# A change to a kernel

A Trainium2 kernel in raw Bass. Each change is traced through the code before it is run; then its result is given, and at the end why.

## The inputs

From the reference program:

~~~python
D_MODEL = 1024
BATCH = 1
SEQ = 256
DEPTH = 1
N_META = 16
BLOCK = 128
PAD_FRONT = BLOCK - N_META
N_HEADS = 8
QK_NOPE = 64
QK_ROPE = 32
V_DIM = 64
Q_LORA = 256
KV_LORA = 128
ROPE_THETA = 10000.0
ATTN_SCALE = (QK_NOPE + QK_ROPE) ** -0.5
ATTN_WIDTH = N_HEADS * V_DIM
CONV_DIM = 512
CONV_GROUPS = 8
CONV_W = 3
MIX_WIDTH = ATTN_WIDTH + CONV_DIM
IN_COLS = Q_LORA + KV_LORA + QK_ROPE + 3 * CONV_DIM
SPLITS = [Q_LORA, Q_LORA + KV_LORA, Q_LORA + KV_LORA + QK_ROPE,
          Q_LORA + KV_LORA + QK_ROPE + CONV_DIM, Q_LORA + KV_LORA + QK_ROPE + 2 * CONV_DIM]
N_GROUPS = 4
EXPERTS_PER_GROUP = 8
N_EXPERTS = N_GROUPS * EXPERTS_PER_GROUP
TOP_K = 2
D_FF = 256
EPS = 1e-6
NEG_INF = -1e30
POOL_WIDTH = 512
POOL_WINDOWS = (2, 4, 8, 16)
N_POOL_GROUPS = len(POOL_WINDOWS)
POOL_GROUP = POOL_WIDTH // N_POOL_GROUPS
N_Q_HEADS = 8
N_KV_HEADS = 2
HEAD_DIM = 64
Q_GROUP = N_Q_HEADS // N_KV_HEADS
Q_WIDTH = N_Q_HEADS * HEAD_DIM
KV_WIDTH = N_KV_HEADS * HEAD_DIM
def setup_inputs(seed=0):
    out = dict(first_inputs(seed))
    for name, value in second_inputs(seed + 1).items():
        if name != "x":
            out[name + "_2"] = value
    return out
def setup_inputs(seed=0):
    import zlib
    import numpy as np
    out = dict(_drawn_inputs(seed))
    spreads = {}
    factors = {'b_group_router': 4.423,
     'b_expert_router': 2.716,
     'norm_mix_2': 3.51,
     'pool_scale_2': 4.219,
     'sink_2': 64.0,
     'norm_ffn_2': 8.0}
    for name, (base, spread) in spreads.items():
        noise = np.random.default_rng([zlib.crc32(name.encode()), seed]).standard_normal(out[name].shape)
        drawn = base * np.exp(spread * noise) if base else spread * noise
        out[name] = __import__('jax').numpy.asarray(drawn.astype(out[name].dtype))
    for name, factor in factors.items():
        out[name] = (out[name] * factor).astype(out[name].dtype)
    return out
~~~

## The kernel

This version passes the check below. Parts that the changes do not touch are left out, as marked.

~~~python
from contextlib import ExitStack
import concourse.bass as bass
from concourse import mybir
F32 = mybir.dt.float32
F32R = mybir.dt.float32r
I32 = mybir.dt.int32
ALU = mybir.AluOpType
ACT = mybir.ActivationFunctionType
AX = mybir.AxisListType
P = 128
D = 1024
DT = D // P
TOK = 256
# ... lines 14 to 18 left out
HEADS = 8
NOPE, ROPE, VD = 64, 32, 64
QKD = NOPE + ROPE
QL, KVL = 256, 128
ZA = QL + KVL + ROPE
CT = 512 // P
# ... lines 25 to 35 left out
HD = 64
# ... lines 37 to 39 left out
SLOT = 2048
# ... lines 41 to 55 left out
ASIDE, ASIDE_WORK, EXTRA = 11, 6, 2
ASIDE_AT = MOE_AT + SLOTS
ASIDE_END = ASIDE_AT + ASIDE
AGAIN = 8
AGAIN_AT = ASIDE_END + SLOTS
AGAIN_END = AGAIN_AT + AGAIN
ASIDE_FROM = WORK - ASIDE_WORK * SLOT
STREAM = B1 + GROUPS * MOE_GROUP + B2 + FFN_SLOTS
C_ID = 0
# ... lines 65 to 89 left out
V_ROUTE = V_SINK + HEADS
V_PG = V_ROUTE + DT * (GROUPS + EXPERTS)
VN = V_PG + 4 * P
TWO_PI = 6.283185307179586
PI_1 = 6.28125
PI_2 = 0.0019350051879882812
PI_3 = TWO_PI - PI_1 - PI_2
ROUND_MAGIC = 12582912.0
PI_F32 = 3.1415925
def two_blocks(nc, x, meta, consts, small, gains, positions, stream, out):
    ctx = ExitStack()
    with ctx:
        def sb(name, shape, dt=F32):
            return ctx.enter_context(nc.sbuf_tensor(name, shape, dt))
        def sem(name):
            return ctx.enter_context(nc.semaphore(name))
        ring = sb("ring", [P, SLOTS, SLOT])
        ring_r = nc.alloc_sbuf_tensor_at("ring_r", [P, SLOTS, SLOT], F32R, offset=nc.sbuf_base - 4 * SLOTS * SLOT)
        h = sb("h", [P, NT, D])
        cst = sb("cst", [P, CN])
# ... lines 110 to 115 stand in the diff
        single = sb("single", [P, 4 * SLOT], F32R)
        yields = nc.alloc_sbuf_tensor_at("yields", [P, SLOT], F32, offset=nc.sbuf_base - 4 * SLOT)
        turned = sb("turned", [P, 2, DT * COLS], F32R)
        turned_w = nc.alloc_sbuf_tensor_at("turned_w", [P, 2 * DT * COLS], F32, offset=nc.sbuf_base - 4 * 2 * DT * COLS)
        def halved(a, n, w):
            return a[:, 0:n * w].rearrange("p (a b) -> p a b", b=w)
        xh = halved(single, NT, D)
        xl = halved(single[:, NT * D:2 * NT * D], NT, D)
        sel = halved(single[:, 2 * SLOT:], NT, PER_GROUP * CAP)
        selT = halved(single[:, 5 * SLOT // 2:], PAIRS, TOK)
        yh = single[:, 3 * SLOT:3 * SLOT + D]
        yl = single[:, 3 * SLOT + D:4 * SLOT]
        HIGHS = 4
        w_hi = [single[:, b * SLOT:(b + 1) * SLOT] for b in range(HIGHS)]
        work_at = -(-nc.sbuf_base // 512) * 512
        work = nc.alloc_sbuf_tensor_at("work", [P, WORK], F32, offset=work_at)
        work_r = nc.alloc_sbuf_tensor_at("work_r", [P, WORK], F32R, offset=work_at)
        top = [0]
        def cut(*shape, dt=F32):
            n = 1
            for s in shape:
                n *= s
            a = (work if dt is F32 else work_r)[:, top[0]:top[0] + n]
            top[0] += n
            assert top[0] <= WORK, top
            if len(shape) == 2:
                return a.rearrange("p (a b) -> p a b", b=shape[1])
            return a
        ps = ctx.enter_context(nc.psum_tensor("ps", [P, 8, 512], F32))
        ident = cst[:, C_ID:C_ID + P]
# ... lines 146 to 160 left out
        qtok = cut(NT, HEADS * QKD)
        cmix = work[:, cmix_at:cmix_at + 2 * NT * 512].rearrange("p (a b) -> p a b", b=512)
        ckvT = cut(COLS)
        qT = cut(HEADS, TOK)
        kT = cut(HEADS, COLS)
        v1 = cut(NT + 1, 3 * VD * HEADS // 2)
# ... lines 167 to 171 left out
        rt = cut(4, HEADS * ROPE // 2)
        ones_s, dg, rs_row = cut(P), cut(COLS), cut(COLS)
        meta_raw = mrg.rearrange("p a b -> p (a b)")[0:META, 0:D]
        x_hi, x_lo = (halved(turned[:, j, :], DT, COLS) for j in range(2))
        mrg_hi, mrg_lo = (halved(turned[:, j, :], DT, TOK) for j in range(2))
# ... lines 177 to 187 left out
                            for i, w in enumerate((FF, FF, TOK)))
        sg = cut(FF)
        htok = cut(FF)
        hid = turned_w[:, 2 * SLOT:2 * SLOT + FF].rearrange("p (a b) -> p a b", b=P)
        logit = cut(NT, GROUPS + EXPERTS)
        rankp = cut(NT, EXPERTS)
        comb = cut(NT, EXPERTS)
        chosen = cut(NT, EXPERTS)
        wsl = cut(PAIRS)
        cnt = cut(EXPERTS)
        assert top[0] <= ASIDE_FROM
        top[0] = 0
        xn2 = cut(NT, D)
        squares_at = top[0]
        at_hi, at_lo = cut(CT, TOK, dt=F32R), cut(CT, TOK, dt=F32R)
        squares = work[:, squares_at:squares_at + NT * D].rearrange("p (a b) -> p a b", b=D)
        yp_hi, yp_lo = cut(4, TOK, dt=F32R), cut(4, TOK, dt=F32R)
        q2T = cut(CT, TOK)
        assert top[0] >= ASIDE_FROM + SLOT
# ... lines 207 to 213 stand in the diff
        gate = cut(DT, 2 * TOK)
        pm2 = cut(3, TOK)
        pt2 = cut(2, TOK)
        dg2 = pt2[:, 0, :]
        u_hi, u_lo = (turned[:, j, 0:DT * TOK].rearrange("p (a b) -> p a b", b=TOK) for j in range(2))
        mg_hi, mg_lo = u_hi, u_lo
        top[0] = gate_at
        fsg, fh = cut(4, TOK), cut(4, TOK)
        fpart, fsum = (work[:, i * 2 * NT * TOK:(i + 1) * 2 * NT * TOK].rearrange("p (a b) -> p a b", b=2 * TOK) for i in range(2))
        fh_hi, fh_lo = cut(4, TOK, dt=F32R), cut(4, TOK, dt=F32R)
        ssx, msx, rsx = scol(3), scol(3), scol(3)
        ssz, msz, rsz = scol(5), scol(5), scol(5)
        nmx, psum_, rinv = scol(16), scol(16), scol(16)
        msm, rsm = scol(4), scol(4)
        ssa, msa, rsa = scol(2), scol(2), scol(2)
        ssb, msb, rsb = scol(2), scol(2), scol(2)
        ssc, msc, rsc = scol(2), scol(2), scol(2)
        ssd, msd, rsd = scol(2), scol(2), scol(2)
        ssc2, msc2, ssd2, msd2 = scol(2), scol(2), scol(2), scol(2)
        sse, mse, rse = scol(2), scol(2), scol(2)
        ssf, msf, rsf = scol(2), scol(2), scol(2)
        ssf2, msf2 = ssc2, msc2
        sse2, mse2 = ssd2, msd2
        nsink = scol(HEADS)
        esink = scol(16)
        posf = scol(3)
        rs_sq, conv_scale = scol(3), scol(4)
# ... lines 241 to 247 stand in the diff
            conv_ps gc_sb conv_done convg_done mrg_high t3_ps c_sb kr_sb q_ps q_sb kn_ps kn_sb v_ps v_sb qr_done
            qt_ps qt_act qt_dve s_ps pad_done cu_done nm_done e_done p_done pt_ps pt_sb o_ps sq_done ssm_ps msm_done
# ... lines 250 to 256 stand in the diff
        def is_aside(n):
            return ASIDE_AT <= n < ASIDE_END or AGAIN_AT <= n < AGAIN_END
        def aside_number(n):
            return n - ASIDE_AT - 1 if n < ASIDE_END else n - AGAIN_AT
        def ring_number(n):
            return n if n < ASIDE_AT else n - ASIDE if n < AGAIN_AT else n - ASIDE - AGAIN
        def ring_entry(r):
            return r if r < ASIDE_AT else r + ASIDE if r + ASIDE < AGAIN_AT else r + ASIDE + AGAIN
        def home(n):
            if not is_aside(n):
                return ring[:, ring_number(n) % SLOTS, :]
            i = aside_number(n)
            if i < 0:
                return yields[:]
            if i >= ASIDE - 1 - EXTRA:
                return extra[:, i - (ASIDE - 1 - EXTRA), :]
            if i in (5, 6):
                return turned_w[:, (i - 5) * SLOT:(i - 4) * SLOT]
            at = ASIDE_FROM + (i + 1 if i < 5 else 0) * SLOT
            return work[:, at:at + SLOT]
        def slot_ready(eng, n):
# ... lines 278 to 284 stand in the diff
                eng.wait_ge(full[ring_number(n) % SLOTS], 16 * (ring_number(n) // SLOTS + 1))
        def count2(n):
            return 16 * (n // SLOTS + 2 + (1 if n % SLOTS < AGAIN else 0))
        def split_slot(k):
            if k < SPLIT1:
                n = k if k < Q_SLOT else k + 2
                return n % SLOTS, full[n % SLOTS], 16 * (n // SLOTS + 1)
            n = k - SPLIT1
            return place2(n), full2[n % SLOTS], count2(n)
        def split_columns(k, half):
            return slice(half * D, 4 * ZA if k < 2 and half else (half + 1) * D)
        def split_high(act, k):
            for half in range(2):
                split_high_half(act, k, half)
        def split_high_half(act, k, half):
            place, came, count = split_slot(k)
            if half == 0:
                if k >= HIGHS:
                    act.wait_ge(split_used, k - HIGHS + 1)
                act.wait_ge(came, count)
            a = split_columns(k, half)
            act.activation(w_hi[k % HIGHS][:, a], ring[:, place, a], ACT.Copy).then_inc(s["whi_done"], 1)
        def split_low_half(dve, k, half):
# ... lines 308 to 310 left out
            dve.tensor_tensor(ring_r[:, place, a], ring[:, place, a], w_hi[k % HIGHS][:, a].bitcast(F32), ALU.subtract
# ... lines 312 to 328 left out
        def qt_bank(hp):
            return (0, 1, 2, 4)[hp]
        def kn_bank(hp):
            return (1, 2, 0, 3)[hp]
        def share_bank(j):
            return (5, 2)[j % 2]
        def gather_bank(t):
            return 4 + t // 2
        def attention_out(act, hp):
            act.wait_ge(s["o_ps"], 4 * (hp + 1))
            act.activation(mrg_hi[:, hp, :], ps[:, 6 + hp % 2, 0:TOK], ACT.Copy, scale=vec[:, V_GATT + hp:V_GATT + hp + 1])
            act.activation(sq[:, hp, :], ps[:, 6 + hp % 2, 0:TOK], ACT.Square).then_inc(s["sq_done"], 1)
        def attention_low(dve, hp):
            dve.wait_ge(s["sq_done"], CT + hp + 1)
            dve.scalar_tensor_tensor(mrg_lo[:, hp, :], ps[:, 6 + hp % 2, 0:TOK], vec[:, V_GATT + hp:V_GATT + hp + 1],
                                     mrg_hi[:, hp, :].bitcast(F32), ALU.mult, ALU.subtract).then_inc(s["att_low"], 1)
        def attention2_out(act, hp):
            act.wait_ge(s["o2_ps"], 4 * (hp + 1))
            act.activation(at_hi[:, hp, :], ps[:, 6 + hp % 2, 0:TOK], ACT.Copy).then_inc(s["o2_sb"], 1)
        def attention2_low(dve, hp):
# ... lines 349 to 354 stand in the diff
                              row2.unsqueeze(1).to_broadcast([P, 2, TOK]), ALU.mult).then_inc(s["g_sb"], 1)
        def turned_bank(t):
            return (4, 5, 2, 3, 0, 1, 6, 7)[t]
        def ffn_banks(m):
            return ps[:, 4 + 2 * (m % 2):6 + 2 * (m % 2), :]
        def ffn_splits(m):
            at = ffn_slot(m)
            after = B2 + FFN_SLOTS if m == F2T - 1 else ffn_slot(m + 1)
            return [n for n in range(at + 2, after + 2) if n < B2 + FFN_SLOTS]
        def ffn_halves(m, part):
            some = [(n, half) for n in ffn_splits(m) for half in range(2)]
            return [] if m == 0 else some[part:part + 1] if part < 2 else some[2:]
        def ffn_slot(m):
            return B2 + m if m < 2 else B2 + 2 + 3 * ((m - 2) // 2) + m % 2
        TILES = [(0, META, 0), (1, P, META), (2, P, META + P)]
        block = ctx.enter_context(nc.Block())
        @block.sync
        def _(sp):
            sp.dma_start(cst[:, 0:C_FIRST], consts[:, 0:C_FIRST]).then_inc(const_in, 16)
            sp.dma_start(h[:, 0, :], x[0:P, :]).then_inc(x_in, 16)
            sp.dma_start(h[:, 1, :], x[P:TOK, :]).then_inc(x1_in, 16)
            sp.dma_start(vec[:, 0:V_RB], small[:, 0:V_RB]).then_inc(const_in, 16)
# ... lines 377 to 379 left out
            aside = range(ASIDE_AT, ASIDE_END)
            order = list(range(2, 11)) + list(aside[9:]) + list(range(11, MOE_AT + 6)) + list(aside[1:6])
            order += [MOE_AT + 6, MOE_AT + 7, *aside[6:8], aside[0], aside[8]]
            order += list(range(ASIDE_END, B1 + LOOPED * MOE_GROUP))
            for n in order:
                if is_aside(n):
                    if n >= AGAIN_AT:
                        sp.wait_ge(used, aside[1] + n - AGAIN_AT + 1)
                    if n == aside[1]:
                        sp.wait_ge(s["o_ps"], 2 * HEADS)
# ... lines 390 to 394 left out
                    if n in aside[9:]:
                        sp.dma_start(home(n), stream[entry_at(n)]).then_inc(extra_full[n - aside[9]], 16)
# ... lines 397 to 431 left out
        def _(act):
            act.dma_start(meta_raw, meta).then_inc(x_in, 16)
            act.dma_start(pos_i[:], positions).then_inc(const_in, 16)
            act.wait_ge(s["init"], 1)
            act.activation(conv_scale[:, 0:1], conv_scale[:, 0:1], ACT.Copy)
            act.wait_ge(const_in, 48)
            for t in range(DT):
                act.wait_ge(s["turn_ps"], t + 1)
                act.activation(x_hi[:, t, :], ps[:, t, 0:COLS], ACT.Copy,
# ... lines 441 to 452 left out
            for i, m, _ in TILES:
# ... lines 454 to 460 left out
                act.activation(zt[0:m, i, q0:ZA], ps[0:m, i, q0:ZA], ACT.Copy, scale=rs).then_inc(s["z_sb"], 1)
            act.wait_ge(s["z_ps"], 4)
            act.activation(rs_row, ps[:, 6, 0:COLS], ACT.Copy).then_inc(s["z_sb"], 1)
# ... lines 464 to 468 left out
            def conv_gate(m):
# ... lines 470 to 472 left out
                act.activation(gct[:, m % 2, 0:TOK + 2], ps[:, conv_bank(m, 0), 0:TOK + 2], ACT.Copy).then_inc(s["gc_sb"], 1)
# ... lines 474 to 480 left out
            for f in range(QL // P):
                act.activation(cqT[:, f, :], ps[:, 1, f * TOK:(f + 1) * TOK], ACT.Copy,
                               scale=vec[:, V_GQ + f:V_GQ + f + 1]).then_inc(s["c_sb"], 1)
            act.wait_ge(s["t3_ps"], 2)
            act.activation(ckvT, ps[:, 2, 0:COLS], ACT.Copy, scale=vec[:, V_GKV:V_GKV + 1]).then_inc(s["c_sb"], 1)
            act.wait_ge(s["t3_ps"], 3)
            act.activation(kT[NOPE:QKD, :, :], ps[NOPE:QKD, 0, 0:COLS].unsqueeze(1).to_broadcast([ROPE, HEADS, COLS]),
                           ACT.Copy).then_inc(s["kr_sb"], 1)
# ... lines 489 to 491 left out
            for i in range(NT):
                act.wait_ge(s["q_ps"], i + 1)
                act.activation(qtok[:, i, :], two_banks(4 + 2 * i)[:, 0:HEADS * QKD], ACT.Copy).then_inc(s["q_sb"], 1)
            act.wait_ge(s["pad_done"], 1)
            for i, m in enumerate((P, P, META)):
                act.wait_ge(s["v_ps"], i + 1)
                act.activation(v1[0:m, i, :].rearrange("p (a j b) -> p a j b", j=3, b=VD)[:, :, 0:3:2, :],
                               ps[0:m, 4 + i, :].rearrange("p (a j b) -> p a j b", j=2, b=VD), ACT.Copy
                               ).then_inc(s["v_sb"], 1)
            for hp in range(0, HEADS // 2, 2):
                act.wait_ge(s["qt_ps"], hp + 1)
                act.activation(qT[0:QKD, 2 * hp:2 * hp + 2, :], ps[0:QKD, qt_bank(hp), :].rearrange("p (a b) -> p a b", b=TOK),
                               ACT.Copy).then_inc(s["qt_act"], 1)
            split_high(act, 7)
            def beside(u):
# ... lines 507 to 517 left out
                if u == 7:
                    act.wait_ge(s["conv_ps"], 3 * CT)
                    conv_square(3)
                    for m in range(CT):
                        act.activation(mrg_hi[:, CT + m, :], mrg[:, m, :], ACT.Copy,
# ... lines 523 to 530 left out
            for u in range(2 * HEADS + 1):
                if u < 2 * HEADS:
# ... lines 533 to 536 left out
                if u:
# ... lines 538 to 542 left out
                    act.activation(pt1[:, w % 2, 0:full_k], ps[:, 3 + w % 2, 0:full_k], ACT.Copy)
                    act.activation(pt1[0:META, w % 2, full_k:full_k + P], ps[0:META, 3 + w % 2, full_k:full_k + P],
                                   ACT.Copy).then_inc(s["pt_sb"], 1)
                    if FILL <= w < FILL + 4 * NT and (w - FILL) % 2:
                        j = (w - FILL) // 2
                        act.wait_ge(s["cm_ps"], j + 1)
                        act.activation(cmix[:, j, :], ps[:, share_bank(j), :], ACT.Copy).then_inc(s["cm_sb"], 1)
# ... lines 550 to 554 left out
            for t in range(DT):
                act.wait_ge(s["turn_ps"], 8 + 2 * (t // 4 + 1))
                act.activation(tT[:, t, 0:P], ps[:, 4 + t // 4, (t % 4) * P:(t % 4 + 1) * P], ACT.Copy,
# ... lines 558 to 562 left out
            for i in range(NT):
                act.wait_ge(s["rs_done"], 3 + i + 1)
                act.activation(xh[:, i, :], h[:, i, :], ACT.Copy, scale=rsb[:, i:i + 1]).then_inc(s["xh_done"], 1)
# ... lines 566 to 574 left out
            def column_half(n):
                return slice(n * 512, (n + 1) * 512)
            def sum_squares(n):
                for i in range(NT):
                    act.wait_ge(s["moe_done"], 1 + n * (i + 1))
                    act.activation(xn2[:, i, column_half(n)], ps[:, 2 * i + n, :], ACT.Square, accum_out=(ssc, ssc2)[n][:, i:i + 1]
                                   ).then_inc(s["ss_done"], 1)
            def moe_group(it, first=False, ending=False):
                for t in (0, 1, 4, 5):
                    act.wait_ge(s["xg_ps"], it * (DT // 2) + (t // 2 + 1))
                    act.activation(xg[:, t, :], ps[:, gather_bank(t), (t % 2) * TOK:(t % 2 + 1) * TOK], ACT.Copy,
# ... lines 586 to 589 left out
                for p in range(PAIRS):
# ... lines 591 to 593 left out
                    act.activation(hid, ps[:, 5, 0:FF].rearrange("p (a b) -> p a b", b=P), ACT.Copy
                                   ).then_inc(s["hid_done"], 1)
                    for n in range(2):
                        act.wait_ge(s["y_ps"], it * (2 * PAIRS) + (2 * p + n + 1))
                        act.activation(yh[:, n * 512:(n + 1) * 512], ps[:, 6 + n, :], ACT.Copy,
# ... lines 599 to 605 left out
                moe_group(it)
            moe_group(final, ending=True)
            def row_squares(i):
                for n, sums in enumerate((ssd, ssd2)):
                    act.wait_ge(s["h2_done"], 2 * i + n + 1)
                    act.activation(xn2[:, i, column_half(n)], h[:, i, column_half(n)], ACT.Square, accum_out=sums[:, i:i + 1]
                                   ).then_inc(s["ss_done"], 1)
            sum_squares(0)
            sum_squares(1)
            split_high(act, SPLIT1)
            row_squares(0)
            act.dma_start(cst[:, C_DIST:], consts[:, C_DIST:]).then_inc(const2_in, 16)
            for t in range(DT):
                act.wait_ge(s["turn_ps"], 16 + t + 1)
                act.activation(u_hi[:, t, :], ps[:, t, 0:TOK], ACT.Copy,
                               scale=vec[:, V_GMIX2 + t:V_GMIX2 + t + 1]).then_inc(s["turn_act"], 1)
            row_squares(1)
            act.dma_start(gain[:], gains[:, 2, :]).then_inc(gain_in, 16)
            split_high(act, SPLIT1 + 1)
            split_high(act, SPLIT1 + 2)
# ... lines 626 to 639 stand in the diff
                    for j in (0, 2):
                        last = act.activation(v2[:, i, :].rearrange("p (a j b) -> p a j b", j=3, b=HD)[:, :, j, :],
                                              ps[:, 6, i * P:(i + 1) * P].rearrange("p (a b) -> p a b", b=HD), ACT.Copy,
                                              scale=rsd[:, i:i + 1])
                last.then_inc(s["v2_sb"], 1)
            for u in range(2 * HEADS + 1):
                if u < 2 * HEADS:
                    hd = u // 2
                    act.wait_ge(s["nm2_done"], u + 1)
                    act.activation(pm2[:, u % 3, :], pm2[:, u % 3, :], ACT.Exp, bias=nmx[:, u:u + 1], scale=-1.0,
                                   accum_out=psum_[:, u:u + 1])
                    act.activation(esink[:, u:u + 1], vec[:, V_SINK + hd:V_SINK + hd + 1], ACT.Exp,
                                   bias=nmx[:, u:u + 1]).then_inc(s["e2_done"], 1)
                if u:
                    w = u - 1
                    act.wait_ge(s["pt2_ps"], w + 1)
                    act.activation(pt2[:, w % 2, :], ps[:, 4 + w % 2, 0:TOK], ACT.Copy).then_inc(s["pt2_sb"], 1)
                    if w >= 4 and w % 4 == 0:
                        attention2_out(act, w // 4 - 1)
# ... lines 659 to 661 left out
                if u < 2 * HEADS:
                    split_high_half(act, SPLIT1 + 7 + u // 2, u % 2)
            attention2_out(act, CT - 1)
            for m in range(4):
                act.wait_ge(s["yp_ps"], m + 1)
                act.activation(yp_hi[:, m, :], ps[:, (4, 5, 0, 1)[m], 0:TOK], ACT.Copy,
                               scale=vec[:, V_PSC + m:V_PSC + m + 1]).then_inc(s["yp_sb"], 1)
            for m in range(DT):
                act.wait_ge(s["g_sb"], m + 1)
                act.activation(gate[:, m, :], gate[:, m, :], ACT.Sigmoid).then_inc(s["sig_done"], 1)
            for m in range(DT):
# ... lines 673 to 675 left out
                act.activation(mg_hi[:, m, :], gate[:, m, 0:TOK], ACT.Copy).then_inc(s["mg_high"], 1)
# ... lines 677 to 684 left out
            for t in range(DT):
                act.wait_ge(s["turn_ps"], 24 + t + 1)
                act.activation(u_hi[:, t, :], ps[:, turned_bank(t), 0:TOK], ACT.Copy,
# ... lines 688 to 694 left out
            for m in range(F2T):
                act.wait_ge(s["f_ps"], m + 1)
                act.activation(fpart[:, m % 2, :].rearrange("p (a b) -> p a b", b=TOK), ffn_banks(m)[:, :, TOK:2 * TOK], ACT.Copy
                               ).then_inc(s["fsg_done"], 1)
                if m == 0:
                    act.wait_ge(s["z2_ps"], 6)
                    act.activation(row2, ps[:, 3, 0:TOK], ACT.Copy).then_inc(s["z2_sb"], 1)
# ... lines 702 to 706 left out
                act.activation(fh_hi[:, m % 4, :], fh[:, m % 4, :], ACT.Copy).then_inc(s["fh_high"], 1)
# ... lines 708 to 712 left out
            def result(i, n):
# ... lines 714 to 716 left out
                act.activation(xn2[:, i, a], xn2[:, i, a], ACT.Copy, scale=rsf[:, i:i + 1]).then_inc(s["y_done"], 1)
# ... lines 718 to 724 left out
        def _(pool):
# ... lines 726 to 739 left out
            pool.wait_ge(const_in, 48)
# ... lines 741 to 753 left out
            pool.memset(pt1[:, 0, P:2 * P], 0.0).then_inc(s["pool_step"], 1)
            steps[0] += 1
            pool.wait_ge(s["pool_step"], steps[0])
            pool.memset(pt1[:, 1, 2 * P:3 * P], 0.0).then_inc(s["pad_done"], 1)
            def add_squares(to, other):
                pool.tensor_tensor(sq[:, to, :], sq[:, to, :], sq[:, other, :], ALU.add).then_inc(s["sqs_done"], 1)
            for k in range(1, CT):
                pool.wait_ge(s["sq_done"], k + 1)
                if k > 1:
                    pool.wait_ge(s["sqs_done"], k - 1)
                add_squares(CT, CT + k)
            for k in range(1, CT - 1):
                pool.wait_ge(s["sq_done"], CT + k + 1)
                if k > 1:
                    pool.wait_ge(s["sqs_done"], CT - 1 + k - 1)
                add_squares(0, k)
            pool.wait_ge(s["msm_done"], 1)
            power(msm, rsm).then_inc(s["rsm_done"], 1)
            for k, (ss, ms, rs) in enumerate(((ssa, msa, rsa), (ssb, msb, rsb))):
                for i in range(NT):
# ... lines 774 to 780 stand in the diff
                pool.tensor_scalar(ms, ss, 1.0 / D, EPS, ALU.mult, ALU.add).then_inc(s["pool_step"], 1)
                steps[0] += 1
            def rstd_halves(count, ss, ms, ms2, rs):
                pool.wait_ge(s["ss_done"], count)
                pool.wait_ge(s["pool_step"], steps[0])
                pool.tensor_scalar(ms2, ss, 1.0 / D, ms, ALU.mult, ALU.add).then_inc(s["pool_step"], 1)
                steps[0] += 1
                pool.wait_ge(s["pool_step"], steps[0])
                power(ms2, rs).then_inc(s["rs_done"], 1)
            half_mean(5 + NT, ssc, msc)
            for i in range(NT):
                a = slice(i, i + 1)
                rstd_halves(5 + NT + i + 1, ssc2[:, a], msc[:, a], msc2[:, a], rsc[:, a])
            for i in range(NT):
                a = slice(i, i + 1)
                half_mean(9 + 2 * i + 1, ssd[:, a], msd[:, a])
                rstd_halves(9 + 2 * i + 2, ssd2[:, a], msd[:, a], msd2[:, a], rsd[:, a])
            for c, w in enumerate(POOL_WINDOWS):
                pool.wait_ge(s["z2_sb"], c + 2)
                src, half, k, wide = zp[:, c, :], 1, 0, TOK + 2 * PAD
                while half < w:
                    back, ahead = (1, 0) if half == 1 else (half // 2, half // 2)
                    lo, hi = half, wide - half + 1
                    pool.tensor_tensor(win[:, k % 2, lo:hi], src[:, lo - back:hi - back],
# ... lines 805 to 807 left out
                    src, half, k = win[:, k % 2, :], 2 * half, k + 1
# ... lines 809 to 813 left out
                pool.tensor_tensor(dp[:, c, :], dp[:, c, :], zp[:, c, PAD:PAD + TOK], ALU.subtract).then_inc(s["dp_done"], 1)
            for i in range(NT):
                a = slice(i, i + 1)
                half_mean(13 + 2 * i + 1, sse[:, a], mse[:, a])
                rstd_halves(13 + 2 * i + 2, sse2[:, a], mse[:, a], mse2[:, a], rse[:, a])
            for i in range(NT):
                a = slice(i, i + 1)
# ... lines 821 to 823 left out
        def _(dve):
# ... lines 825 to 834 left out
            dve.wait_ge(const_in, 48)
            for t in range(DT):
                dve.wait_ge(s["turn_act"], t + 1)
                dve.scalar_tensor_tensor(x_lo[:, t, :], ps[:, t, 0:COLS], vec[:, V_GMIX + t:V_GMIX + t + 1],
                                         x_hi[:, t, :].bitcast(F32), ALU.mult, ALU.subtract).then_inc(s["turn_dve"], 1)
# ... lines 840 to 861 left out
            for i, m, c in TILES:
                last = dve.tensor_scalar(dg[0:m, c:c + m], ident[0:m, 0:m], rs_sq[0:m, i:i + 1], None, ALU.mult)
# ... lines 864 to 868 left out
            def rope(x1, x2, cos, sin, o1, o2, temps):
# ... lines 870 to 874 left out
                dve.tensor_tensor(o1, a, b, ALU.subtract)
# ... lines 876 to 914 left out
            def q_rope(i):
                dve.wait_ge(s["q_sb"], i + 1)
                q = halves(qtok[:, i, :], QKD)
                c, sn = (tabs[:, j, (1 + i) * NR:(2 + i) * NR].unsqueeze(1).to_broadcast([P, HEADS, NR]) for j in (0, 1))
                x1, x2 = q[:, :, NOPE:NOPE + NR], q[:, :, NOPE + NR:QKD]
                rope(x1, x2, c, sn, x1, x2, [halves(rt[:, j, :], NR) for j in range(4)]).then_inc(s["qr_done"], 1)
            for hp in range(HEADS // 2):
# ... lines 922 to 927 left out
            for hp in range(1, HEADS // 2, 2):
# ... lines 929 to 932 left out
            def beside(u):
# ... lines 934 to 948 left out
                if u == 8:
                    for m in range(CT):
                        dve.wait_ge(s["mrg_high"], m + 1)
                        dve.scalar_tensor_tensor(mrg_lo[:, CT + m, :], mrg[:, m, :], vec[:, V_GCONV + m:V_GCONV + m + 1],
                                                 mrg_hi[:, CT + m, :].bitcast(F32), ALU.mult, ALU.subtract
# ... lines 954 to 959 left out
            for u in range(2 * HEADS + 1):
                if u < 2 * HEADS:
# ... lines 962 to 991 left out
            def added(i):
                dve.wait_ge(s["rs_done"], 1 + i + 1)
                dve.wait_ge(s["gmix_done"], i + 1)
                for n in range(2):
                    a = slice(n * 512, (n + 1) * 512)
# ... lines 997 to 1034 left out
            dve.tensor_tensor(rt_(1, GROUPS), gl, wide(gmax, GROUPS), ALU.subtract).then_inc(s["route_a"], 1)
# ... lines 1036 to 1043 left out
            dve.tensor_tensor(rt_(12, 1), m2, m1, ALU.subtract).then_inc(s["route_a"], 1)
            dve.tensor_tensor(chosen, h1, h2, ALU.add).then_inc(s["chosen_done"], 1)
            def low_rows(i):
                dve.wait_ge(s["xh_done"], i + 1)
                dve.scalar_tensor_tensor(xl[:, i, :], h[:, i, :], rsb[:, i:i + 1], xh[:, i, :].bitcast(F32),
                                         ALU.mult, ALU.subtract).then_inc(s["xl_done"], 1)
# ... lines 1050 to 1091 left out
            def column_half(n):
                return slice(n * 512, (n + 1) * 512)
# ... lines 1094 to 1097 left out
            def moe_group(it, ranks=None, ahead=None, first=False, shared=False, ending=False):
# ... lines 1099 to 1112 left out
                for p in range(PAIRS):
# ... lines 1114 to 1126 left out
                    for n in range(2):
                        dve.wait_ge(s["yh_done"], it * (2 * PAIRS) + (2 * p + n + 1))
                        dve.scalar_tensor_tensor(yl[:, n * 512:(n + 1) * 512], ps[:, 6 + n, :], wsl[:, p:p + 1],
                                                 yh[:, n * 512:(n + 1) * 512].bitcast(F32), ALU.mult, ALU.subtract
# ... lines 1131 to 1137 left out
            dve.tensor_scalar(nsink, vec[:, V_SINK:V_SINK + HEADS], -1.0, None, ALU.mult)
# ... lines 1139 to 1149 left out
            for i in range(NT):
                dve.wait_ge(s["rs_done"], 5 + i + 1)
                dve.wait_ge(s["gmoe_done"], 3 + i)
                for n in range(2):
                    a = column_half(n)
                    dve.scalar_tensor_tensor(h[:, i, a], mixb[:, i, a], rsc[:, i:i + 1], h[:, i, a], ALU.mult, ALU.add
                                             ).then_inc(s["h2_done"], 1)
            for t in range(DT):
                dve.wait_ge(s["turn_act"], 16 + t + 1)
                dve.scalar_tensor_tensor(u_lo[:, t, :], ps[:, t, 0:TOK], vec[:, V_GMIX2 + t:V_GMIX2 + t + 1],
                                         u_hi[:, t, :].bitcast(F32), ALU.mult, ALU.subtract).then_inc(s["turn_dve"], 1)
            split_low(dve, SPLIT1)
            split_low_half(dve, SPLIT1 + 1, 0)
            for i in range(NT):
                dve.wait_ge(s["rs_done"], 7 + i + 1)
                last = dve.tensor_scalar(dg2[:, i * P:(i + 1) * P], ident, rsd[:, i:i + 1], None, ALU.mult)
            last.then_inc(s["xn_done"], 1)
            split_low_half(dve, SPLIT1 + 1, 1)
            dve.wait_ge(s["z2_sb"], 1)
            dve.wait_ge(s["zpad_done"], 1)
            for c in range(4):
                dve.wait_ge(s["z2_ps"], c + 1 if c < 3 else 5)
                dve.tensor_tensor(zp[:, c, PAD:PAD + TOK], ps[:, c, 0:TOK], row2, ALU.mult).then_inc(s["z2_sb"], 1)
                if c == 2:
                    split_low(dve, SPLIT1 + 2)
            dve.wait_ge(const2_in, 48)
            for c in range(CT):
                dve.wait_ge(s["q2_ps"], c + 1)
                dve.scalar_tensor_tensor(q2T[:, c, :], ps[:, 4 + c, 0:TOK], cst[:, C_QS + c:C_QS + c + 1], row2,
# ... lines 1179 to 1190 stand in the diff
                    hd, i = u // 2, u % 2
                    dve.wait_ge(s["s2_ps"], u + 1)
                    dve.tensor_tensor_reduce(pm2[:, u % 3, :], ps[:, 2 + u % 2, 0:TOK],
                                             cst[:, C_DIST + i * TOK:C_DIST + (i + 1) * TOK],
                                             -(2.0 ** (-8.0 * (hd + 1) / HEADS)), nsink[:, hd:hd + 1],
                                             ALU.add, ALU.min, nmx[:, u:u + 1]).then_inc(s["nm2_done"], 1)
                if u:
                    w = u - 1
                    dve.wait_ge(s["e2_done"], w + 1)
                    link(dve.tensor_tensor(psum_[:, w:w + 1], psum_[:, w:w + 1], esink[:, w:w + 1], ALU.add))
                    link(dve.reciprocal(rinv[:, w:w + 1], psum_[:, w:w + 1]))
                    dve.tensor_scalar(pm2[:, w % 3, :], pm2[:, w % 3, :], rinv[:, w:w + 1], None, ALU.mult
                                      ).then_inc(s["p2_done"], 1)
                    if w >= 5 and w % 4 == 1:
                        attention2_low(dve, w // 4 - 1)
                    if w % 2 == 1:
                        gate_out(dve, w // 2)
                if u == 1:
                    split_low(dve, SPLIT1 + 6)
# ... lines 1210 to 1212 left out
            for m in range(4):
                dve.wait_ge(s["yp_sb"], m + 1)
                dve.scalar_tensor_tensor(yp_lo[:, m, :], ps[:, (4, 5, 0, 1)[m], 0:TOK], vec[:, V_PSC + m:V_PSC + m + 1],
                                         yp_hi[:, m, :].bitcast(F32), ALU.mult, ALU.subtract).then_inc(s["yp_low"], 1)
            for m in range(DT):
# ... lines 1218 to 1226 left out
                dve.tensor_tensor(mg_lo[:, m, :], gate[:, m, 0:TOK], mg_hi[:, m, :].bitcast(F32), ALU.subtract
# ... lines 1228 to 1235 left out
            for t in range(DT):
                dve.wait_ge(s["turn_act"], 24 + t + 1)
                dve.scalar_tensor_tensor(u_lo[:, t, :], ps[:, turned_bank(t), 0:TOK], vec[:, V_GFFN2 + t:V_GFFN2 + t + 1],
                                         u_hi[:, t, :].bitcast(F32), ALU.mult, ALU.subtract).then_inc(s["turn_dve"], 1)
            for i in range(NT):
                dve.wait_ge(s["rs_done"], 9 + i + 1)
                last = dve.tensor_scalar(dg2[:, i * P:(i + 1) * P], ident, rse[:, i:i + 1], None, ALU.mult)
# ... lines 1243 to 1248 left out
            for m in range(F2T):
# ... lines 1250 to 1252 left out
                if m == 0:
                    dve.wait_ge(s["z2_sb"], 6)
                dve.wait_ge(s["fh_sum"], 3 * m + 1)
                dve.tensor_tensor(fsum[:, m % 2, 0:TOK], fsum[:, m % 2, 0:TOK], row2, ALU.mult).then_inc(s["fh_sum"], 1)
# ... lines 1257 to 1262 left out
                dve.tensor_tensor(fh_lo[:, m % 4, :], fh[:, m % 4, :], fh_hi[:, m % 4, :].bitcast(F32), ALU.subtract
# ... lines 1264 to 1278 left out
        def _(pe):
            def mm(o, lhsT, rhs, start, stop, **kw):
                return pe.matmul(o, lhsT, rhs, start=start, stop=stop, **kw)
            def turn(o, a, rows=P):
                return pe.transpose(o, a, ident[0:rows, 0:rows])
# ... lines 1284 to 1306 left out
            pe.wait_ge(const_in, 48)
# ... lines 1308 to 1372 left out
            for hp in range(HEADS // 2):
# ... lines 1374 to 1379 left out
            for i in range(NT):
# ... lines 1381 to 1384 left out
                for b, lo, hi in ((0, 0, 512), (1, 512, HEADS * QKD)):
                    for f in range(QL // P):
                        last = mm(ps[:, 4 + 2 * i + b, 0:hi - lo], cqT[:, f, i * P:(i + 1) * P],
                                  ring[:, Q_SLOT, f * HEADS * QKD + lo:f * HEADS * QKD + hi], f == 0, f == QL // P - 1)
                last.then_inc(s["q_ps"], 1)
            for i, m in enumerate((P, P, META)):
                pe.wait_ge(s["q_sb"], (1, 1, 2)[i])
                mm(ps[0:m, 4 + i, :], ckvT[:, i * P:i * P + m], wkv[:, HEADS * NOPE:HEADS * (NOPE + VD)], True, True
                   ).then_inc(s["v_ps"], 1)
            conv_part(4)
            pe.wait_ge(s["kn_sb"], HEADS // 2)
            pe.wait_ge(s["qr_done"], NT)
            pe.wait_ge(s["v_sb"], 1)
            for hp in range(HEADS // 2):
# ... lines 1399 to 1410 left out
            def scores(u):
                hd, i = u // 2, u % 2
# ... lines 1413 to 1415 left out
                mm(ps[:, u % 2, 0:nk], qT[:, hd, i * P:(i + 1) * P], kT[:, hd, 0:nk], True, True
# ... lines 1417 to 1428 left out
            def values(u):
                hd, i = u // 2, u % 2
                pe.wait_ge(s["pt_sb"], u + 1)
                if hd >= 4 and u % 4 == 0:
                    pe.wait_ge(s["att_low"], hd // 2 - 1)
                o = ps[:, 6 + (hd // 2) % 2, i * P:(i + 1) * P]
                c = (3 * (hd // 2) + hd % 2) * VD
# ... lines 1436 to 1452 left out
            for u in range(2 * HEADS):
                if u + 2 < 2 * HEADS:
# ... lines 1455 to 1483 left out
            values(2 * HEADS - 1)
# ... lines 1485 to 1561 left out
            def moe_group(it, g, moe_slot, freed, first=False, shared=False, ending=False):
# ... lines 1563 to 1653 left out
                def scatter(p, n, tiles=range(NT)):
# ... lines 1655 to 1657 left out
                    for i in tiles:
# ... lines 1659 to 1663 left out
                        if ending and p == PAIRS - 1 and (n or i):
                            end.then_inc(s["moe_done"], 1)
# ... lines 1666 to 1699 left out
            for i in range(NT):
                for t in range(DT):
                    pe.wait_ge(s["h2_done"], 2 * i + t // 4 + 1)
# ... lines 1703 to 1712 left out
            for c in range(2):
# ... lines 1714 to 1717 left out
                last.then_inc(s["z2_ps"], 1)
            for c in range(2, 4):
                if c == 3:
                    pe.wait_ge(s["xn_done"], 2)
                    for i in range(NT):
                        last = mm(ps[:, 7, i * P:(i + 1) * P], ones, dg2[:, i * P:(i + 1) * P], True, True)
                    last.then_inc(s["z2_ps"], 1)
                chunk(ps[:, c, 0:TOK], SPLIT1 + 1, c % 2, (u_hi, u_lo), frees=1 if c == 2 else 0).then_inc(s["z2_ps"], 1)
            for c in range(CT):
                if c == 3:
                    pe.wait_ge(s["z2_sb"], 1)
                chunk(ps[:, 4 + c, 0:TOK], SPLIT1 + 2 + c // 2, c % 2, (u_hi, u_lo), frees=1 - c % 2).then_inc(s["q2_ps"], 1)
            pe.wait_ge(s["z2_sb"], 2)
            chunk(ps[:, 0, 0:TOK], SPLIT1 + 4, 0, (u_hi, u_lo), frees=1).then_inc(s["k2_ps"], 1)
            def values(i):
                for t in range(DT):
                    begin, last = triple(ps[:, 6, i * P:(i + 1) * P], [u[:, t, i * P:(i + 1) * P] for u in (u_hi, u_lo)],
                                         [w[:, D + t * P:D + (t + 1) * P] for w in split_pair(SPLIT1 + 4)], t == 0, t == DT - 1)
                return last
# ... lines 1737 to 1754 stand in the diff
                    pe.wait_ge(s["pt2_sb"], u - 1)
                for k in range(NT):
                    last = turn(ps[:, 4 + u % 2, k * P:(k + 1) * P], pm2[:, u % 3, k * P:(k + 1) * P])
                last.then_inc(s["pt2_ps"], 1)
            def values2(u):
                hd, i = u // 2, u % 2
                kv = hd // 4
                pe.wait_ge(s["pt2_sb"], u + 1)
                if u == 0:
                    pe.wait_ge(s["v2_sb"], 1)
                if hd >= 4 and u % 4 == 0:
                    pe.wait_ge(s["o2_low"], hd // 2 - 1)
                o = ps[:, 6 + (hd // 2) % 2, i * P:(i + 1) * P]
                c = (3 * kv + hd % 2) * HD
                for k in range(NT):
                    last = mm(o, v2[:, k, c:c + 2 * HD], pt2[:, u % 2, k * P:(k + 1) * P], u % 4 == k == 0,
                              u % 4 == 3 and k == NT - 1, skip_group_check=True)
                last.then_inc(s["o2_ps"], 1)
            pe.wait_ge(s["q2_sb"], CT)
            pe.wait_ge(s["z2_sb"], 5)
            scores2(0)
            scores2(1)
            values(1).then_inc(s["v2_ps"], 1)
            for u in range(2 * HEADS):
                m = u // 2
                if u % 2 == 0 and m >= 2:
                    pe.wait_ge(s["g_sb"], m - 1)
                last = chunk(ps[:, m % 2, (u % 2) * TOK:(u % 2 + 1) * TOK], SPLIT1 + 5 + m, u % 2, (u_hi, u_lo), frees=1 - u % 2)
                if u % 2:
                    last.then_inc(s["g_ps"], 1)
                if u + 2 < 2 * HEADS:
# ... lines 1786 to 1789 left out
            values2(2 * HEADS - 1)
            for c in range(4):
                pe.wait_ge(s["dp_done"], c + 1)
                if c == 2:
                    pe.wait_ge(s["g_sb"], DT)
# ... lines 1795 to 1833 left out
            def ffn_gate_up(m):
# ... lines 1835 to 1838 left out
                for b in range(2):
                    if m == 1 and b == 0:
# ... lines 1841 to 1843 left out
                        last.then_inc(s["z2_ps"], 1)
# ... lines 1845 to 1857 left out
            def ffn_down(i2):
# ... lines 1859 to 1861 left out
                if i2 == 0:
                    pe.wait_ge(s["z2_sb"], 6)
# ... lines 1864 to 1883 left out
def shape_constants():
# ... lines 1885 to 1897 left out
    for m in range(CT):
        c[:, C_QS + m] = HD ** -0.5 * 2.0 ** (8.0 * (2 * m + 1 + (np.arange(P) >= HD)) / HEADS)
# ... lines 1900 to 1927 left out
def weight_stream(inputs):
# ... lines 1929 to 1932 left out
    out = np.zeros((STREAM, P, SLOT), np.float32)
# ... lines 1934 to 1948 left out
    for c in range(0, len(chunks), 2):
        if c == 4:
            put(w["w_uq"])
            kv = w["w_ukv"].reshape(KVL, HEADS, NOPE + VD)
            put(kv[:, :, 0:NOPE].reshape(KVL, -1), kv[:, :, NOPE:].reshape(KVL, -1))
# ... lines 1954 to 2010 left out
~~~

## The check

Each version is built for the chip and then run in the instruction-level simulator with its race detector on. The run must end, and the outputs must be finite and agree with the reference within bounds. A version can fail by a data race, a semaphore race, a deadlock, NaN or inf, wrong values, a read of memory that it has not written, or a refusal by the build. The simulator fills memory that was never written with NaN and refuses most reads of bytes that still belong to an earlier tile.

## Change 1, to the kernel above

~~~diff
--- before.py
+++ after.py
@@ -110,6 +110,7 @@
         vec = sb("vec", [P, VN])
         gain = sb("gain", [P, D])
         extra = sb("extra", [P, EXTRA, SLOT])
+        extra_r = nc.alloc_sbuf_tensor_at("extra_r", [P, EXTRA, SLOT], F32R, offset=nc.sbuf_base - 4 * EXTRA * SLOT)
         stat = sb("stat", [P, 160])
         pos_i = sb("pos_i", [P, NT], I32)
         rounds_i = sb("rounds_i", [P, 2], I32)
@@ -207,7 +208,9 @@
         zp = cut(4, TOK + 2 * PAD)
         win = cut(2, TOK + 2 * PAD)
         dp = cut(4, TOK)
-        k2T = cut(4, TOK)
+        k2T = cut(TOK)
+        q2_split = halved(extra_r[:, 0, :], HEADS, TOK)
+        k2_split = halved(extra_r[:, 1, :], 6, TOK)
         v2 = cut(NT, 2 * 3 * HD)
         row2 = cut(TOK)
         gate_at = top[0]
@@ -241,7 +244,7 @@
         x_in, x1_in, out_st = sem("x_in"), sem("x1_in"), sem("out_st")
         const_in, const2_in, gain_in = sem("const_in"), sem("const2_in"), sem("gain_in")
         full = [sem(f"slot_full{i}") for i in range(SLOTS)]
-        extra_full = [sem(f"extra_full{i}") for i in range(EXTRA)]
+        extra_full = [const_in, sem("extra_full")]
         full2 = [sem(f"slot2_full{i}") for i in range(SLOTS)]
         used, split_used = sem("slots_used"), sem("split_used")
         names = """init ss_done rs_done xn_done turn_ps turn_act turn_dve z_ps z_sb rz_done zn_done kr_done
@@ -250,7 +253,7 @@
             rsm_done mix_ps mix_done h1_done xh_done xl_done hst_ps hst_sb lg_ps route_a route_b
             chosen_done rank_ps rounds_done sgu_ps ssg_done hs_done cms_done gmix_done gmoe_done dve_step pool_step sin_in tab_done
             sel_done rank_step st_ps st_sb xg_ps xg_act xg_dve gu_ps sg_done ht_done ht_ps hid_done y_ps yh_done yl_done
-            moe_done h2_done z2_ps z2_sb q2_ps q2_sb k2_ps k2_sb v2_ps v2_sb g_ps g_sb zpad_done dp_done
+            moe_done h2_done z2_ps z2_sb q2_ps q2_sb k2_ps qk_high qk_low v2_ps v2_sb g_ps g_sb zpad_done dp_done
             yp_ps yp_sb s2_ps nm2_done e2_done p2_done pt2_ps pt2_sb o2_ps o2_sb sig_done br_ps br_sb
             mg_done h3_ps h3_done f_ps fsg_done fh_sum fh_high fh_done facc_ps whi_done wlo_done o2_low yp_low mg_sum mg_high att_low cm_ps cm_sb sqs_done h4_done hg_done y_done""".split()
         s = {n: sem(n) for n in names}
@@ -278,7 +281,7 @@
             if n == ASIDE_AT:
                 eng.wait_ge(x1_in, 32)
             elif ASIDE_END - EXTRA <= n < ASIDE_END:
-                eng.wait_ge(extra_full[n - (ASIDE_END - EXTRA)], 16)
+                eng.wait_ge(extra_full[n - (ASIDE_END - EXTRA)], 64 if n == ASIDE_END - EXTRA else 16)
             elif is_aside(n):
                 eng.wait_ge(full2[aside_number(n)], 16 if n < ASIDE_END else 32)
             else:
@@ -349,6 +352,35 @@
             dve.wait_ge(s["o2_sb"], hp + 1)
             dve.tensor_tensor(at_lo[:, hp, :], ps[:, 6 + hp % 2, 0:TOK], at_hi[:, hp, :].bitcast(F32), ALU.subtract
                               ).then_inc(s["o2_low"], 1)
+        def q2_rows(hd, low):
+            return slice(HD, P) if hd % 2 != low else slice(0, HD)
+        def q2_high(act, c):
+            act.wait_ge(s["q2_sb"], c + 1)
+            for hd in (2 * c, 2 * c + 1):
+                rows = q2_rows(hd, 0)
+                last = act.activation(q2_split[rows, hd, :], q2T[rows, c, :], ACT.Copy)
+            last.then_inc(s["qk_high"], 1)
+        def q2_low(dve, c):
+            dve.wait_ge(s["qk_high"], c + 1)
+            for hd in (2 * c, 2 * c + 1):
+                rows = q2_rows(hd, 0)
+                last = dve.tensor_tensor(q2_split[q2_rows(hd, 1), hd, :], q2T[rows, c, :], q2_split[rows, hd, :].bitcast(F32),
+                                         ALU.subtract)
+            last.then_inc(s["qk_low"], 1)
+        def k2_high(act, kv):
+            act.wait_ge(s["q2_sb"], CT + 1)
+            rows = slice(kv * HD, (kv + 1) * HD)
+            for other in (kv, 1 - kv):
+                act.activation(k2_split[other * HD:(other + 1) * HD, kv, :], k2T[rows, :], ACT.Copy).then_inc(s["qk_high"], 1)
+        def k2_low(dve, kv):
+            dve.wait_ge(s["zpad_done"], 3)
+            dve.wait_ge(s["qk_high"], CT + 2 * kv + 1)
+            rows = slice(kv * HD, (kv + 1) * HD)
+            for odd in (kv, 1 - kv):
+                to = slice(odd * HD, (odd + 1) * HD)
+                last = dve.tensor_tensor(k2_split[to, 2 + 2 * kv + odd, :], k2T[rows, :], k2_split[rows, kv, :].bitcast(F32),
+                                         ALU.subtract)
+            last.then_inc(s["qk_low"], 1)
         def gate_out(dve, m):
             dve.wait_ge(s["g_ps"], m + 1)
             dve.tensor_tensor(gate[:, m, :].rearrange("p (a b) -> p a b", b=TOK), ps[:, m % 2, :].rearrange("p (a b) -> p a b", b=TOK),
@@ -626,14 +658,14 @@
             act.wait_ge(s["z2_ps"], 4)
             act.activation(row2, ps[:, 7, 0:TOK], ACT.Copy).then_inc(s["z2_sb"], 1)
             split_high(act, SPLIT1 + 3)
+            q2_high(act, 0)
             split_high(act, SPLIT1 + 4)
+            q2_high(act, 1)
+            q2_high(act, 2)
             split_high(act, SPLIT1 + 5)
-            act.wait_ge(s["zpad_done"], 3)
-            act.wait_ge(s["k2_ps"], 2)
-            for c in range(2):
-                rows = slice((1 - c) * HD, (2 - c) * HD)
-                last = act.activation(k2T[rows, c + 1, :], ps[rows, 1, 0:TOK], ACT.Copy)
-            last.then_inc(s["k2_sb"], 1)
+            q2_high(act, 3)
+            k2_high(act, 0)
+            k2_high(act, 1)
             def values_out():
                 act.wait_ge(s["v2_ps"], 1)
                 for i in range(NT):
@@ -774,7 +806,7 @@
                     pool.wait_ge(s["ss_done"], 1 + NT * k + i + 1)
                     rstd(ss[:, i:i + 1], ms[:, i:i + 1], rs[:, i:i + 1], D, s["rs_done"])
             pool.wait_ge(used, AGAIN_END)
-            for a in (zp, win, k2T, v2):
+            for a in (zp, win, extra_r[:, 1, 2 * TOK:6 * TOK].bitcast(F32), v2):
                 pool.memset(a, 0.0).then_inc(s["zpad_done"], 1)
             def half_mean(count, ss, ms):
                 pool.wait_ge(s["ss_done"], count)
@@ -1179,12 +1211,13 @@
                                          ALU.mult, ALU.mult).then_inc(s["q2_sb"], 1)
                 if c % 2 == 0:
                     split_low(dve, SPLIT1 + 3 + c // 2)
+                if c:
+                    q2_low(dve, c - 1)
+            q2_low(dve, CT - 1)
             dve.wait_ge(s["k2_ps"], 1)
-            dve.wait_ge(s["zpad_done"], 3)
-            for c in range(2):
-                rows = slice(c * HD, (c + 1) * HD)
-                last = dve.tensor_tensor(k2T[rows, 3 * c, :], ps[rows, 0, 0:TOK], row2[rows, :], ALU.mult)
-            last.then_inc(s["k2_sb"], 1)
+            dve.tensor_tensor(k2T, ps[:, 0, 0:TOK], row2, ALU.mult).then_inc(s["q2_sb"], 1)
+            k2_low(dve, 0)
+            k2_low(dve, 1)
             split_low(dve, SPLIT1 + 5)
             for u in range(2 * HEADS + 1):
                 if u < 2 * HEADS:
@@ -1737,18 +1770,17 @@
             split_ready(SPLIT1 + 4, 1)
             pe.wait_ge(s["q2_sb"], 3)
             values(0)
-            pe.wait_ge(s["k2_sb"], 1)
-            pe.wait_ge(s["z2_sb"], 3)
-            mm(ps[0:HD, 1, 0:TOK], ident[:, HD:P], k2T[:, 3, :], True, True)
-            mm(ps[HD:P, 1, 0:TOK], ident[:, 0:HD], k2T[:, 0, :], True, True).then_inc(s["k2_ps"], 1)
             def scores2(u):
                 hd, i = u // 2, u % 2
-                if u == 2:
-                    pe.wait_ge(s["k2_sb"], 2)
+                kv = hd // 4
+                if u % 8 == 0:
+                    pe.wait_ge(s["qk_high"], CT + 2 * kv + 2)
+                    pe.wait_ge(s["qk_low"], CT + kv + 1)
                 if u >= 2:
                     pe.wait_ge(s["nm2_done"], u - 1)
-                mm(ps[:, 2 + u % 2, 0:TOK], q2T[:, hd // 2, i * P:(i + 1) * P], k2T[:, 2 * (hd // 4) + hd % 2, :],
-                   True, True).then_inc(s["s2_ps"], 1)
+                q = q2_split[:, hd, i * P:(i + 1) * P]
+                mm(ps[:, 2 + u % 2, 0:TOK], q, k2_split[:, kv, :], True, False)
+                mm(ps[:, 2 + u % 2, 0:TOK], q, k2_split[:, 2 + 2 * kv + hd % 2, :], False, True).then_inc(s["s2_ps"], 1)
             def turn_probs2(u):
                 pe.wait_ge(s["p2_done"], u + 1)
                 if u >= 2:
~~~

### Trace

1. Hunks in order.
- Alias `extra_r` (F32R) over `extra`.
- `k2T` shrinks to `cut(TOK)`; `q2_split` [P,8,256] in `extra_r[:,0,:]`, `k2_split` [P,6,256] in `extra_r[:,1,:]`.
- `extra_full[0]` becomes `const_in`; `extra_full[1]` is a new semaphore.
- `k2_sb` is replaced by `qk_high`, `qk_low`.
- `slot_ready` waits for 64 on `extra_full[0]`.
- New `q2_rows`, `q2_high`, `q2_low`, `k2_high`, `k2_low`.
- ACT: the copy from bank 1 goes, with waits `zpad_done` 3 and `k2_ps` 2; high calls are added.
- Pool: the third memset now clears `extra_r[:,1,512:1536]` as F32.
- DVE: `q2_low`, one full-height `k2T` product from bank 0, `k2_low`.
- PE: two swap matmuls into bank 1 go, with waits `k2_sb` 1 and `z2_sb` 3; `scores2` issues two F32R matmuls into banks 2 and 3.

2. Shapes and alias. The offset `nc.sbuf_base - 4 * EXTRA * SLOT` directly follows `extra`, so it covers exactly its 16384 bytes per partition. 8×256 = 2048 and 6×256 = 1536 fit in a slot. `work` use falls by 768 elements, after the assert on `ASIDE_FROM + SLOT`. The semaphore count drops by one, loses one name and gains two: unchanged.

3. Increments of `const_in`. The printed code has three of 16 before the change:
- SP: `cst[:, 0:C_FIRST]`.
- SP: `vec[:, 0:V_RB]`.
- ACT: `act.dma_start(pos_i[:], positions).then_inc(const_in, 16)`.

ACT, Pool, DVE and PE each wait `const_in` ≥ 48, which was the full total. The change adds a fourth: `sp.dma_start(home(n), stream[entry_at(n)]).then_inc(extra_full[n - aside[9]], 16)` for n = `aside[9]` gives index 0, which is `const_in`. `ASIDE_END - EXTRA` = `ASIDE_AT` + 9 = `aside[9]`, so the wait for 64 matches the new total. That wait is sound.

4. Is the fourth increment ordered after the waits for 48? The order is `range(2, 11)`, then `aside[9:]`. For n = `aside[9]` the printed waits are `n >= AGAIN_AT` (false) and `n == aside[1]` (false). Lines 377 to 379, 390 to 394 and 397 to 431 are left out, and they hold any ring waits for n = 2 to 10.
- `AGAIN` = 8 with `n % SLOTS < AGAIN` in `count2`, `full2[aside_number(n)]` with aside numbers up to 7, and nine loads placed before the extra loads suggest a ring of about 11 slots, so these early loads would need no wait on `used`. `SLOTS` itself is not printed.
- No printed line makes SP wait on `const_in`, or on any engine that passed 48, before this DMA.
- The `pos_i` load is issued by ACT, on a different queue, so no SP order covers it.

5. What 48 now means. Four DMAs add 64 in total, and 48 can be reached by `cst`, `vec` and the extra load without `pos_i`. The Trainium skill, "DMA: Bandwidth & Descriptors", states that HWDGE completion is not FIFO per issuing engine. It also states that when DMAs in flight share a semaphore, one DMA's early completions can fill the count for another. Four waiters at 48 can be met by different increments, on the printed lines, at the start of the run.

6. `q2_sb` counts. DVE increments 1 to 4 for c = 0 to 3, and 5 for `k2T`. `q2_high(c)` waits c+1; `k2_high` waits `CT + 1` = 5. All come from one engine. PE's waits for 3 and 4 keep their meaning.

7. `qk_high` and `qk_low`.
- ACT gives `qk_high` 1 to 4, then 5 and 6 (kv 0: other 0, 1), then 7 and 8 (kv 1: other 1, 0).
- `k2_low(0)` waits 5 and reads `k2_split[0:64,0]`, written by the fifth increment. `k2_low(1)` waits 7 and reads `k2_split[64:128,1]`, the seventh.
- `qk_low` runs 1 to 4, then 5 and 6.
- `scores2(0)` waits 6 and 5; `scores2(8)` waits 8 and 6. u = 15 reads head 7 and columns 1 and 2+2+1 = 5, covered since u = 8.

8. Deadlock? ACT: high(S+3), q2_high 0, high(S+4), q2_high 1 and 2, high(S+5), q2_high 3. DVE: q0, low(S+3), q1, q2_low 0, q2, low(S+4), q2_low 1, q3, q2_low 2 and 3.
- `q2_ps` 3 and 4 use slot S+3, whose low half follows q0 alone.
- high(S+4) and high(S+5) wait for `split_used` of S and S+1, freed before the q chunks finish.
- `k2_ps` needs low(S+4), which precedes DVE's wait on it.

No cycle forms among the printed waits.

9. Coverage and values.
- Even head: the high part lies in rows 0:64 and the low part in 64:128; odd heads are reversed. All 128 rows are written.
- `k2_split[:,kv]` holds the high key in both halves, so the first matmul gives (qh+ql)·kh.
- Column 2+2kv+odd holds the low key in the rows of qh and zeros elsewhere, so the second gives qh·kl.
- `k2_low` waits for `zpad_done` 3, the third memset.
- Both inputs of each subtraction start at the same partition; only the output, in some of them, moves to the other half.
- The memset writes through an F32 bitcast into bytes a F32R matmul reads; the Trainium skill does not say whether the builder refuses that.

10. Reuse of `extra`. Pool's memset follows `pool.wait_ge(used, AGAIN_END)`, past entries `aside[9:]`. ACT's first write follows `q2_sb`, then `q2_ps` from PE, whose MoE matmuls complete in program order before it. Any readers of `extra` on other engines would be in lines left out.

11. Removed waits.
- `z2_sb` 3 freed bank 1 from the `zp` read; `pe.wait_ge(s["z2_sb"], 5)` precedes all later writes to it.
- `k2_sb` 1 freed bank 0 from the `k2T` read. The next write is the u = 0 `chunk`, after `qk_low` 5, which DVE posts after that read.
- `k2T` is read by `k2_low` next on DVE; the wait `qk_high` 5 passes through ACT's wait on `q2_sb` 5, so that read-after-write is ordered.
- `q2_low` reads `q2T` through the same chain.

12. Weighing. The split attention closes on counts, coverage and banks. The F32 memset leaves a small chance of a build refusal. The open fault is the shared `const_in`: the waits for 48 now have four contributing DMAs on two queues, and no printed line orders the new one after them. It is met in the opening phase, before any other changed code. The forecast is a semaphore race, unless a left-out SP wait orders the extra load.

Verdict before the run: it fails with a semaphore race (chance of passing: 30 in 100).

### Result

The version passed the check. It also gave the right result on a Trainium2 chip.

## Why change 1 passed

A near version read memory that it had not written, or went out of bounds:

~~~text
RuntimeError: Attempt to read data for sbuf tensor extra_r_50 (id: 13) accessed memory that's potentially conflicting with
  - extra (line 103, 
~~~

From that version to this one:

~~~diff
--- before.py
+++ after.py
@@ -807,5 +807,5 @@
                     rstd(ss[:, i:i + 1], ms[:, i:i + 1], rs[:, i:i + 1], D, s["rs_done"])
             pool.wait_ge(used, AGAIN_END)
-            for a in (zp, win, extra[:, 1, 2 * TOK:6 * TOK], v2):
+            for a in (zp, win, extra_r[:, 1, 2 * TOK:6 * TOK].bitcast(F32), v2):
                 pool.memset(a, 0.0).then_inc(s["zpad_done"], 1)
             def half_mean(count, ss, ms):
~~~

The near version's fault lies in the pad of `k2_split`. The second `scores2` matmul reads all 128 rows of `k2_split[:, 2 + 2 * kv + hd % 2, :]` under the name `extra_r`. `k2_low` writes only 64 rows of each of columns 2 to 5; the other 64 come from Pool's memset of elements 512 to 1536.

The near version cleared `extra[:, 1, 2 * TOK:6 * TOK]`: the same bytes, another name. The message refuses a read of `extra_r_50` as conflicting with `extra`; the reader is likely that matmul. The rule comes from the message and the check, not a skill page: for most reads, bytes read under one tensor's name must last have been written under it. `extra_r[:, 1, 2 * TOK:6 * TOK].bitcast(F32)` meets it. `q2_split` and columns 0 and 1 are fully written under `extra_r` by `q2_high`, `q2_low` and `k2_high`. On a chip both memsets would zero the same bytes (near version not run there).

The shared `const_in` remains in the passing version. An SP wait in the left-out lines likely holds the `aside[9]` load until PE's wait for 48, met then by the first three loads alone, has passed. Without one, the Trainium skill, "DMA: Bandwidth & Descriptors", states that one DMA's completions can fill another's count, and a right result would not exclude that.

The trace in hindsight. Step 4 went wrong: "suggest a ring of about 11 slots, so these early loads would need no wait on `used`". `SLOTS` is not printed, and the same step cites `n % SLOTS < AGAIN` without testing the guess. `order` points lower: six MoE entries, then `MOE_AT + 6, MOE_AT + 7`, then `ASIDE_END`, with `ASIDE_AT = MOE_AT + SLOTS`, which gives `SLOTS` = 8 if the stream has no gap. Entries 8 to 10 then reuse slots 0 to 2 and precede `aside[9]` on SP. They likely wait on `split_used`, behind `pe.wait_ge(const_in, 48)`. Step 5 rested on that guess; step 12 named the exception, a left-out SP wait, but still forecast the race.

Step 9 found the memset as the writer of the pad but asked only about the bitcast, not the name `extra_r`. Step 11 skipped ACT's removed `zpad_done` 3: `k2_high` writes elements 0 to 512, outside the memset.

To carry over. When a change reads reused SBUF through a new alias, check that every byte read, zero padding included, was last written under that alias. When a DMA joins a semaphore that others already wait on, work out the ring size from the load order before calling the new increment unordered.
